# A change to a kernel

A Trainium2 kernel in raw Bass. Each change is traced through the code before it is run; then its result is given, and at the end why.

## The inputs

From the reference program:

~~~python
D_MODEL = 1024
BATCH = 1
SEQ = 1024
DEPTH = 2
DEC_BATCH = 8
DEC_SEQ = 1
PAST_LEN = 2048
PAGE_SIZE = 128
N_MEM = 256
MEM_HEADS = 4
MEM_HD = D_MODEL // MEM_HEADS
FOX_HEADS = 8
FOX_HD = 64
FOX_WIDTH = FOX_HEADS * FOX_HD
Q_BLOCK = 128
POOL_WINDOWS = (2, 4, 8, 16)
POOL_GROUPS = len(POOL_WINDOWS)
POOL_WIDTH = D_MODEL // 2
POOL_GC = POOL_WIDTH // POOL_GROUPS
POOL_BUF = max(POOL_WINDOWS) - 1
SSM_HEADS = 16
SSM_HD = 64
SSM_INNER = SSM_HEADS * SSM_HD
SSM_GROUPS = 2
SSM_STATE = 128
CONV_W = 4
SSM_CHUNK = 128
CONV_CH = SSM_INNER + 2 * SSM_GROUPS * SSM_STATE
GMLP_WIDTH = D_MODEL // 2
GMLP_GROUPS = 4
GMLP_GC = GMLP_WIDTH // GMLP_GROUPS
GMLP_CHUNK = 128
D_FF = -(-8 * D_MODEL // (3 * 256)) * 256
ALPHA = (2 * DEPTH) ** 0.25
BETA = (8 * DEPTH) ** -0.25
LN_EPS = 1e-5
N_AB = (DEPTH + 1) // 2
N_CD = DEPTH // 2
AB_IN = 3 * FOX_WIDTH + FOX_HEADS + POOL_WIDTH
AB_OUT = FOX_WIDTH + POOL_WIDTH
CD_IN = SSM_INNER + CONV_CH + SSM_HEADS + 2 * GMLP_WIDTH
~~~

The reference program's inputs, by name, type and shape:

~~~text
x_prompt: float32 [1, 1024, 1024]
x_sample: float32 [8, 1, 1024]
cache_fox_k: float32 [1, 160, 128, 8, 64]
cache_fox_v: float32 [1, 160, 128, 8, 64]
cache_fox_logf: float32 [1, 160, 128, 8]
state_pool: float32 [1, 8, 15, 512]
state_conv: float32 [1, 8, 3, 1536]
state_ssm: float32 [1, 8, 16, 64, 128]
cache_mem_k: float32 [2, 8, 256, 4, 256]
cache_mem_v: float32 [2, 8, 256, 4, 256]
page_table: int32 [8, 16]
mem_prompt: float32 [1, 256, 1024]
w_in_ab: float32 [1, 1024, 2056]
b_forget: float32 [1, 8]
w_pool: float32 [1, 4, 128, 128]
pool_scale: float32 [1, 512]
w_out_ab: float32 [1, 1024, 1024]
w_in_cd: float32 [1, 1024, 3600]
conv_w: float32 [1, 4, 1536]
conv_b: float32 [1, 1536]
dt_bias: float32 [1, 16]
a_log: float32 [1, 16]
d_skip: float32 [1, 16]
ssm_norm_w: float32 [1, 1024]
gmlp_ln_g: float32 [1, 512]
gmlp_ln_b: float32 [1, 512]
w_spatial: float32 [1, 4, 128, 128]
b_spatial: float32 [1, 4, 128]
w_out_cd: float32 [1, 1536, 1024]
ln_mix_g: float32 [2, 1024]
ln_mix_b: float32 [2, 1024]
w_xq: float32 [2, 1024, 1024]
w_xk: float32 [2, 1024, 1024]
w_xv: float32 [2, 1024, 1024]
w_xo: float32 [2, 1024, 1024]
ln_x_g: float32 [2, 1024]
ln_x_b: float32 [2, 1024]
w_gate: float32 [2, 1024, 2816]
w_up: float32 [2, 1024, 2816]
w_down: float32 [2, 2816, 1024]
ln_ff_g: float32 [2, 1024]
ln_ff_b: float32 [2, 1024]
~~~

## The kernel

This version passes the check below. Parts that the changes do not touch are left out, as marked.

~~~python
from contextlib import ExitStack
import concourse.bass as bass
from concourse import mybir
F32 = mybir.dt.float32
F32R = mybir.dt.float32r
I32 = mybir.dt.int32
ALU = mybir.AluOpType
ACT = mybir.ActivationFunctionType
AX = mybir.AxisListType
RMAX = bass.bass_isa.ReduceOp.max
RADD = bass.bass_isa.ReduceOp.add
ds = bass.ds
P = 128
D = 1024
DC = D // P
SEQ = 1024
NT = SEQ // P
DECB = 8
TOK = SEQ + DECB
# ... lines 20 to 22 left out
ALPHA = (2 * DEPTH) ** 0.25
LN_EPS = 1e-5
BIG = 1e30
FH, FD = 8, 64
FW = FH * FD
PAGE, NPG = 128, 16
# ... lines 29 to 31 left out
NMEM, MH, MD = 256, 4, 256
SH, SD, SN, SG = 16, 64, 128, 2
SI = SH * SD
# ... lines 35 to 40 left out
def hybrid_step(nc, A, O):
    with ExitStack() as ctx:
        sems = {}
        def sem(name):
            if name not in sems:
                sems[name] = ctx.enter_context(nc.semaphore(name))
            return sems[name]
        def sb(name, shape, dt=F32, at=None):
            return (at or ctx).enter_context(nc.sbuf_tensor(name, shape, dt))
# ... lines 50 to 60 left out
        raw_w = sb("raw_w", [P, 2, DC, P])
        under_w = ExitStack()
        beside_halves = sb("beside_halves", [P, 2, DC, P], F32, under_w)
        head_too = sb("head_too", [P, 2, SEQ], F32, under_w)
# ... lines 65 to 93 left out
        dskip = sb("dskip", [P, DC])
# ... lines 95 to 98 left out
        xs_area = ExitStack()
        xs = sb("xs", [P, 2, DC, TOK], F32R, xs_area)
        rest = ExitStack()
# ... lines 102 to 111 left out
        rest = ExitStack()
# ... lines 113 to 115 left out
        rest = ExitStack()
        v_by_sums = sb("v_by_sums", [P, 2, D], F32, rest)
        rest.close()
        rest = ExitStack()
# ... lines 120 to 140 left out
        xs_area = ExitStack()
# ... lines 142 to 152 left out
        vpage = sb("vpage", [P, 4, 2, FW], F32, xs_area)
        s_own = sb("s_own", [P, 2, FW], F32, xs_area)
        dlt_s = sb("dlt_s", [P, 4, DECB], F32, xs_area)
        xs_area.close()
        xs_area = ExitStack()
        mkv = sb("mkv", [P, 4, 2, D], F32, xs_area)
        qbx = sb("qbx", [P, 2, D], F32, xs_area)
        probx = sb("probx", [P, 2, D], F32, xs_area)
        pTx = sb("pTx", [P, 2, 2 * MH, P], F32, xs_area)
        qn_area = ExitStack()
        qn = sb("qn", [DECB, D], F32, qn_area)
        qn_area.close()
        smz = sb("smz", [P, DECB, 2, MH, DECB], F32, xs_area)
        xs_area.close()
        rest = ExitStack()
        sb("beside_xs", [P, 2, DC, TOK], F32R, rest)
        xbc = sb("xbc", [P, 12, TOK], F32, rest)
        acc = sb("acc", [P, 2, TOK], F32, rest)
        work = sb("work", [P, 4, 1024], F32, rest)
        tail = sb("tail", [P, 12, CONVW - 1 + DECB], F32, rest)
        convT = sb("convT", [P, 12, DECB, CONVW - 1], F32, rest)
        acs_n = sb("acs_n", [P, NT, SH], F32, rest)
        ends = sb("ends", [P, SH, NT], F32, rest)
        sdt = sb("sdt", [P, 2, DC, DECB], F32, rest)
        dec_end = sb("dec_end", [P, NT, SH], F32, rest)
        dec_chunk = sb("dec_chunk", [P, SH, NT], F32, rest)
        ys = sb("ys", [P, DC, DECB], F32, rest)
        rest.close()
        rest = ExitStack()
        sb("beside_xs_too", [P, 2, DC, TOK], F32R, rest)
        sb("under_yd", [P, DC, TOK], F32, rest)
        yd_lo = sb("yd_lo", [P, 4, TOK], F32R, rest)
        rest.close()
        b_nat = work[:, 0:2].rearrange("p a (i n) -> p (a i) n", n=2 * SN)
        cbT = work[:, 2:4].rearrange("p g (i n) -> p g i n", n=P)
        xs_area = ExitStack()
        xdt = sb("xdt", [P, NT, SI], F32, xs_area)
# ... lines 190 to 195 stand in the diff
        xs_area = ExitStack()
        gv = sb("gv", [P, 4, TOK], F32, xs_area)
        gu = sb("gu", [P, 4, TOK], F32, xs_area)
        sst = sb("sst", [P, DECB, DC, SN], F32, xs_area)
        xs_area.close()
        xs_area = ExitStack()
        yd_hi = sb("yd_hi", [P, 4, TOK], F32R, xs_area)
        xs_area.close()
        ps = ctx.enter_context(nc.psum_tensor("ps", [P, 8, 512], F32))
# ... lines 205 to 208 left out
        STEPS = {
            "pe": ("colsT_ready", "gate_logits0", "gate_logits1", "gate_logits2", "gate_turned", "qT_ready", "lfT_ready", "gate_sums",
                    "gate_rowsT", "stateT_ready", "ulastT_ready", "s_natT_ready", "u_mapped0", "u_mapped1", "u_mapped2", "u_mapped3", "own_spread", "s_values_ready",
                    "convT_turned", "dt_logits0", "dt_logits1", "dt_logits2", "dt_turned", "dt_sums",
                    "dt_rowsT", "tailT_ready", "s_bcT_ready", "lastT_ready", "wmT_turned", "v_rowT"),
# ... lines 214 to 222 left out
        pe_steps, act_steps, dve_steps, pool_steps = (sem(f"{e}_steps") for e in ("pe", "act", "dve", "pool"))
        marked = {e: 0 for e in STEPS}
        def step(name):
            return next(names.index(name) + 1 for names in STEPS.values() if name in names)
        def mark(name):
            e = next(e for e, names in STEPS.items() if name in names)
            marked[e] += 1
            assert marked[e] == step(name), (name, marked[e])
            return 1
        w_loaded = [sem("w_loaded0"), sem("w_loaded1")]
        hi_ready, lo_ready, tile_done = sem("hi_ready"), sem("lo_ready"), sem("tile_done")
# ... lines 234 to 243 left out
        def load_tile(sp, s, g, src):
            sp.wait_ge(hi_ready, 2 * g - 1 + s)
            sp.wait_ge(lo_ready, 2 * g - 1 + s)
            sp.dma_start(raw_w[:, s], src).then_inc(w_loaded[s], 16)
        def load_pair(sp, g, src0, src1, nk=DC, first=False):
            for s, src in enumerate((src0, src1)):
                if not first:
                    sp.wait_ge(hi_ready, 2 * g - 1 + s)
                    sp.wait_ge(lo_ready, 2 * g - 1 + s)
                sp.dma_start(raw_w[:, s, 0:nk, :], src).then_inc(w_loaded[s], 16)
        def split_hi(act, s, g, first=False):
            act.wait_ge(w_loaded[s], 16 * (g + 1))
            if not first:
                act.wait_ge(tile_done, 2 * g - 1 + s)
            act.copy(spl_w[:, s, 0], raw_w[:, s]).then_inc(hi_ready, 1)
        def split_lo(dve, s, g):
            dve.wait_ge(hi_ready, 2 * g + s + 1)
            dve.tensor_tensor(spl_w[:, s, 1], raw_w[:, s], spl_w[:, s, 0].bitcast(F32),
                              ALU.subtract).then_inc(lo_ready, 1)
        def product_tile(pe, s, g, act_in, nk=DC, n=NB, width=TB, first=False, split=None):
            pe.wait_ge(lo_ready, 2 * g + s + 1)
# ... lines 265 to 275 left out
            mm.then_inc(tile_done, 1)
        def product_pair(pe, g, act_in, split):
            for s in range(2):
                pe.wait_ge(lo_ready, 2 * g + s + 1)
                pe.wait_ge(set_free[s], g)
            for k in range(DC):
                pe.wait_ge(split[0], split[1] + k + 1)
                for s in range(2):
# ... lines 284 to 287 left out
                    if k == DC - 1:
                        mm.then_inc(tile_done, 1)
# ... lines 290 to 297 left out
        G0, G1, at = {}, {}, 0
# ... lines 299 to 303 left out
        COL = {"ln_mix_g": 0, "ln_mix_b": 16, "ln_x_g": 32, "ln_x_b": 48, "ln_ff_g": 64,
# ... lines 305 to 313 left out
        def chain(eng, name):
            s, n = sem(name + "_chain"), chains.setdefault(name, [0])
            def then(ins):
                n[0] += 1
                ins.then_inc(s, 1)
                eng.wait_ge(s, n[0])
            return then
# ... lines 321 to 420 left out
        def sp_stream(sp, name, src, nk=DC, skip=0):
# ... lines 422 to 551 left out
        def act_ab_in(act):
            def evac_to(c0, scale):
                def evac(s, i, g):
                    act.activation(blocks(chunk(proj, c0 + 2 * i + s)), ps_set[s], ACT.Copy,
                                   scale=scale).then_inc(set_free[s], 1)
# ... lines 557 to 655 left out
        def dve_gate_sums(dve):
# ... lines 657 to 659 left out
            within, total = ps[:, 6, 0:n].rearrange("p (n h) -> p h n", h=FH), gate(2, FH)
# ... lines 661 to 782 left out
        def act_pool(act):
# ... lines 784 to 787 left out
            for g in range(4):
# ... lines 789 to 791 left out
                act.activation(proj[:, 12 + g, 0:SEQ], y_ps[g % 2], ACT.Copy,
                               scale=col("pool_scale", g)).then_inc(sem("pool_copied"), 1)
            act.wait_ge(sem("pool_products"), 5)
            for g in range(4):
                ins = act.activation(proj[:, 12 + g, SEQ:TOK], ps[:, 0, DECB * g:DECB * (g + 1)], ACT.Copy,
                                     scale=col("pool_scale", g))
# ... lines 798 to 896 left out
        page_loaded = [sem(f"page_loaded{slot}") for slot in range(4)]
        pages_used = sem("pages_used")
        N_STEP = DECB * NPG // 2
# ... lines 900 to 955 left out
        def dve_sample_softmax(dve):
# ... lines 957 to 959 left out
            past = sc[:, :, :, 0:NPG]
# ... lines 961 to 1020 left out
        def dve_sample_out(dve):
            dve.wait_ge(pe_steps, step("s_values_ready"))
            p_new = ps[:, 7, 128:192].rearrange("p (b c r) -> p r c b", b=DECB, r=2)
            for r in range(2):
                rs = slice(FD * r, FD * (r + 1))
                ins = dve.tensor_tensor(s_new[rs], proj[rs, 8:12, SEQ:TOK], p_new[rs, r], ALU.mult)
# ... lines 1027 to 1154 left out
        def dve_residual(alpha, ln=None, scaled=None):
            def evac(s, i, g):
# ... lines 1157 to 1159 left out
                if scaled:
                    scaled(dve.tensor_tensor(blocks(gated[s]), ps_set[s], blocks(rstd), ALU.mult))
                    ins = dve.tensor_tensor(chunk(x, 2 * i + s), chunk(x, 2 * i + s), gated[s], ALU.add)
                elif alpha:
                    ins = dve.scalar_tensor_tensor(out=xm, in0=xm, scalar=ALPHA, in1=ps_set[s], op0=ALU.mult, op1=ALU.add)
                else:
                    ins = dve.tensor_tensor(xm, xm, ps_set[s], ALU.add)
# ... lines 1167 to 1221 left out
        def act_norm_stats(act, ln):
# ... lines 1223 to 1227 left out
            for t in range(NB):
                act.wait_ge(sem("ln_dve_step"), n + t + 1)
                ins = act.activation(third(sum_sq, t), third(sum_sq, t), ACT.Ln, bias=eps[:, 0:1])
# ... lines 1231 to 1264 left out
        LN_G, LN_B = [], []
# ... lines 1266 to 1465 left out
        def act_cross(act, L):
# ... lines 1467 to 1472 left out
            for i in range(NT + 2):
                if i < NT:
# ... lines 1475 to 1478 left out
                    for h in range(MH):
                        m = MH * (i % 2) + h
                        act.activation(probx[:, i % 2, NMEM * h:NMEM * (h + 1)],
                                       ps[:, 2 * (i % 2) + h // 2, NMEM * (h % 2):NMEM * (h % 2 + 1)], ACT.Exp,
                                       bias=nmax[:, m:m + 1], accum_out=rsum[:, m:m + 1]).then_inc(sem("x_exp"), 1)
# ... lines 1484 to 1499 left out
        def dve_cross(dve, L, hi0):
            N0 = NT * L
            then = chain(dve, "dve")
            def keys(b):
                dve.wait_ge(sem(f"mkv_loaded{b % 4}"), 16 * (3 * L + b // 4 + 1))
                dve.wait_ge(sem(f"q_row_loaded{b % 2}"), 16 * (DECB // 2 * (L + 1) + b // 2 + 1))
                for a in range(2):
                    for h in range(MH):
                        kv = mkv[:, b % 4, a, MD * h:MD * (h + 1)]
                        ins = dve.tensor_tensor_reduce(kv, kv, qbx[:, b % 2, MD * h:MD * (h + 1)], 1.0, 0.0,
# ... lines 1510 to 1544 left out
            for b in range(DECB):
                ins = dve.tensor_tensor(smz[:, b, :, :, b], smx[:, b], smr[:, 3, b].unsqueeze(1).to_broadcast([P, 2, MH]), ALU.mult)
# ... lines 1547 to 1628 left out
        LAST = 3 * DEPTH - 1
# ... lines 1630 to 1638 left out
        def act_last_norm(act):
            act_norm_stats(act, LAST)
            for k in range(DC):
                act.wait_ge(sem("ln_shifted"), DC * LAST + k + 1)
                act.activation(x[:, k], x[:, k], ACT.Identity, bias=cols[:, LN_B[LAST] + k:LN_B[LAST] + k + 1],
                               scale=cols[:, LN_G[LAST] + k:LN_G[LAST] + k + 1]).then_inc(sem("ln_x"), 1)
# ... lines 1645 to 1669 left out
        acs_d = scratch("acs_d", [SH, SEQ])
# ... lines 1671 to 1710 left out
        def act_cd_in(act):
            def spill(name):
                c0, m0, func = SPILL[name]
                def evac(s, i, g):
# ... lines 1715 to 1718 left out
                    act.activation(blocks(acc[:, s]), ps_set[s], func).then_inc(set_free[s], 1)
                    act.wait_ge(set_free[s], g + 1)
                    act.dma_start(spill_d[ds(c0 + 2 * i + s, 1)].rearrange("a p n -> (a p) n"), acc[:, s]).then_inc(spilled[s], 16)
# ... lines 1722 to 1724 left out
            act.copy(convT[:], ps[:, 7, 0:288].rearrange("p (c b j) -> p c b j", c=12, b=DECB)).then_inc(act_steps, mark("convT_ready"))
# ... lines 1726 to 1731 left out
            def conv_out(c, s):
                settle(act, 5 - s)
                act.wait_ge(sem("conv_sum"), c + 1)
                act.activation(chunk(xbc, c), acc[:, s], ACT.Silu).then_inc(sem("conv_done"), 1)
            g0 = G0["cd_xbc"]
            def body(i, first=False):
                for s in range(2):
                    g, c = g0 + i, 2 * i + s
                    split_hi(act, 1 - s, g + s)
                    act.wait_ge(tile_done, 2 * g + s + 1)
                    settle(act, s)
                    act.activation(blocks(chunk(xbc, c)), ps_set[s], ACT.Copy).then_inc(sem("raw_ready"), 1)
# ... lines 1744 to 1748 left out
                    act.activation(blocks(acc[:, s]), ps_set[s], ACT.Identity,
                                   bias=cols[:, ds(COL["conv_b"] + c, 1)],
                                   scale=cols[:, ds(COL["conv_w"] + 36 + c, 1)]).then_inc(set_free[s], 1)
# ... lines 1752 to 1757 left out
        def dve_cd_in(dve):
# ... lines 1759 to 1764 left out
            def taps(s, i, g):
# ... lines 1766 to 1769 left out
                dve.tensor_copy(tail[:, ds(c, 1)].rearrange("p a n -> p (a n)"), raw[:, SEQ - CONVW + 1:TOK]).then_inc(sem("tail_ready"), 1)
                for j in range(1, CONVW):
# ... lines 1772 to 1775 left out
                    dve.scalar_tensor_tensor(out=acc[:, s, j:SEQ], in0=raw[:, 0:SEQ - j], scalar=w, in1=acc[:, s, j:SEQ],
                                             op0=ALU.mult, op1=ALU.add).then_inc(sem("tap_done"), 1)
                    st = convT[:, ds(c, 1), :, CONVW - 1 - j].rearrange("p a b -> p (a b)")
                    dve.scalar_tensor_tensor(out=acc[:, s, SEQ:TOK], in0=st, scalar=w, in1=acc[:, s, SEQ:TOK],
                                             op0=ALU.mult, op1=ALU.add).then_inc(sem("tap_done"), 1)
# ... lines 1781 to 1786 left out
        def dve_dt(dve):
            then = chain(dve, "dve")
            dve.wait_ge(act_steps, step("dt_ln"))
            log1p_fix(dve, then, gate(1, SH), gate(2, SH), gate(3, SH), gate(4, SH))
            then(dve.scalar_tensor_tensor(out=dt_n, in0=dt_n, scalar=0.0, in1=gate(2, SH), op0=ALU.max, op1=ALU.add))
            dve.scalar_tensor_tensor(out=gate(1, SH), in0=dt_n, scalar=-1.0, in1=h_vec[:, 2].unsqueeze(1).to_broadcast([P, NT + 1, SH]),
                                     op0=ALU.mult, op1=ALU.mult).then_inc(dve_steps, mark("da_ready"))
        def dve_dt_sums(dve):
            then = chain(dve, "dve")
            n = NT * SH
            dve.wait_ge(pe_steps, step("dt_sums"))
            dve.tensor_copy(gates[:, 2, 0:n].rearrange("p (h i) -> p h i", h=SH), ps[:, 6, 0:n].rearrange("p (i h) -> p h i", h=SH))
            dve.tensor_copy(ends[:], ps[:, 6, n:2 * n].rearrange("p (i h) -> p h i", h=SH))
            then(dve.tensor_copy(acs_n[:], ps[:, 6, 0:n].rearrange("p (i h) -> p i h", h=SH)))
            dve.tensor_tensor(dec_end[:], ends[:].rearrange("p h i -> p i h"), acs_n[:], ALU.subtract).then_inc(dve_steps, mark("dec_diff"))
        def pe_cd_prep(pe):
            pe.wait_ge(set_free[0], G1["cd_gv"])
            pe.wait_ge(set_free[1], G1["cd_gv"])
            pe.wait_ge(sem("tail_ready"), 12)
            for c in range(12):
                mm = pe.transpose(ps[0:CONVW - 1 + DECB, 3 + c // 4, P * (c % 4):P * (c % 4 + 1)], tail[:, c], ident[:])
            mm.then_inc(pe_steps, mark("tailT_ready"))
            pe.wait_ge(sem("conv_done"), 12)
            pe.wait_ge(set_free[0], G1["cd_gv"])
            for c in range(4):
                mm = pe.transpose(ps[0:DECB, 0, P * c:P * (c + 1)], xbc[:, 8 + c, SEQ:TOK], ident[:])
            mm.then_inc(pe_steps, mark("s_bcT_ready"))
            pe.wait_ge(act_steps, step("dt_token_rows"))
            for q in range(4):
                g, i0 = q // 2, 4 * (q % 2)
                if q >= 2:
                    pe.wait_ge(sem("cb_ready"), q - 1)
                for i in range(i0, i0 + 4):
                    cols_ = slice(P * i, P * (i + 1))
                    mm = pe.matmul(ps[:, 6 + q % 2, P * (i - i0):P * (i - i0 + 1)], xbc[:, 8 + g, cols_], xbc[:, 10 + g, cols_],
# ... lines 1822 to 1824 left out
            for i in range(NT):
# ... lines 1826 to 1833 left out
                mm.then_inc(sem("xT_nat"), 1)
        def act_cd_prep(act):
            act_token_rows(act, "dt", SH)
            act.dma_start(acs_d.rearrange("h (i p) -> (h i) p", p=P), token_rows).then_inc(sem("cd_rows_out"), 16)
            s_decay = gate(4, SH)[0:DECB, NT]
            act.activation(s_decay, gate(1, SH)[0:DECB, NT], ACT.Exp).then_inc(act_steps, mark("s_decay_ready"))
# ... lines 1840 to 1843 left out
            act.wait_ge(dve_steps, step("dec_diff"))
            act.activation(dec_end[:], dec_end[:], ACT.Exp).then_inc(sem("dec_ready"), 1)
            act.activation(dec_chunk[:], ends[:], ACT.Exp).then_inc(sem("dec_ready"), 1)
            act.wait_ge(tile_done, 2 * G1["cd_gv"])
            act.wait_ge(pe_steps, step("tailT_ready"))
            act.copy(ctail[:].rearrange("p (a n) -> p a n", a=3), ps[0:CONVW - 1 + DECB, 3:6, :]).then_inc(act_steps, mark("ctail_ready"))
# ... lines 1850 to 1853 left out
            act.copy(bc_row[:], ps[0:DECB, 0, :]).then_inc(act_steps, mark("s_bc_ready"))
            act.wait_ge(act_steps, step("s_bc_ready"))
            act.dma_start(bc_d, bc_row[:]).then_inc(sem("cd_rows_out"), 16)
            for i in range(NT):
                act.wait_ge(sem("xT_nat"), i + 1)
                act.copy(b_nat[:, i], ps[:, 4 + i % 2, 0:2 * SN]).then_inc(sem("b_nat_ready"), 1)
        def dve_cd_prep(dve):
            for q in range(4):
                g, i0 = q // 2, 4 * (q % 2)
# ... lines 1863 to 1869 stand in the diff
                dve.tensor_tensor(xdt[:, i].rearrange("p (h d) -> p h d", h=SH),
                                  ps[:, b:b + 2, :].rearrange("p a (h d) -> p (a h) d", d=SD),
                                  dt_n[:, i].unsqueeze(2).to_broadcast([P, SH, SD]), ALU.mult).then_inc(sem("xdt_ready"), 1)
        def sp_cd_prep(sp):
            sp.wait_ge(sem("cd_rows_out"), 64)
            for w in range(2):
                for r in range(2):
                    sp.dma_start(sdt[SD * r:SD * (r + 1), w],
                                 sd_d[w].rearrange("(c r) b -> r c b", r=2)[r:r + 1].to_broadcast([SD, DC, DECB])).then_inc(sem("sdt_in"), 16)
            sp.wait_ge(sem("stored"), 16 * N_STORED_CD)
            sp.sem_inc(sem("cd_rows_stored"), 1)
        def pool_states(pool):
# ... lines 1882 to 1884 left out
            for i in range(NT):
                pool.wait_ge(sem("xdt_ready"), i + 1)
                if i >= 2:
                    pool.wait_ge(sem("state_products"), i - 1)
                pool.tensor_tensor(acc[:, i % 2, 0:SI].rearrange("p (h d) -> p h d", h=SH), xdt[:, i].rearrange("p (h d) -> p h d", h=SH),
                                   dec_end[:, i].unsqueeze(2).to_broadcast([P, SH, SD]), ALU.mult).then_inc(sem("weighed"), 1)
        def dve_states(dve):
            then = chain(dve, "dve")
# ... lines 1893 to 1898 stand in the diff
                                           dec_chunk[:, :, i].unsqueeze(2).to_broadcast([P, SH, SD]), ALU.mult))
                dve.wait_ge(sem("state_products"), i + 1)
                b = 4 + 2 * (i % 2)
                src = ps[:, b:b + 2, :].rearrange("p a (h d) -> p (a h) d", d=SD)
                if i:
                    dve.tensor_tensor(h, h, src, ALU.add).then_inc(sem("state_ready"), 1)
                else:
                    dve.tensor_copy(h, src).then_inc(sem("state_ready"), 1)
        def pe_states(pe):
            pe.wait_ge(sem("b_nat_ready"), NT)
            pe.wait_ge(act_steps, step("dt_token_rows"))
            pe.wait_ge(sem("cb_ready"), 4)
            for i in range(NT):
# ... lines 1912 to 1914 left out
                for g in range(SG):
                    mm = pe.matmul(ps[:, 4 + 2 * (i % 2) + g, :], b_nat[:, i, SN * g:SN * (g + 1)], acc[:, i % 2, 512 * g:512 * (g + 1)],
                                   start=True, stop=True)
                mm.then_inc(sem("state_products"), 1)
            pe.wait_ge(sem("state_ready"), NT)
            pe.wait_ge(sem("xdt_ready"), NT)
            for c in range(DC):
                mm = pe.transpose(ps[:, 4 + c // 4, P * (c % 4):P * (c % 4 + 1)], hprev[:, NT - 1, P * c:P * (c + 1)], ident[:])
            mm.then_inc(pe_steps, mark("lastT_ready"))
# ... lines 1924 to 2033 stand in the diff
        first_w = xbc[:, 9, GW:GW + 4]
        first_b = xbc[:, 9, GW + 4:GW + 8]
        s_tmp = xbc[:, 9, GW + 8:GW + 40].rearrange("p (g b) -> p g b", g=4)
        v_row = xbc[0:DECB, 10, 0:GW]
        bcb = flat.rearrange("p (b n) -> p b n", b=DECB)
        rstd, gated = xbc[:, 8], (xbc[:, 9], xbc[:, 10])
        def z_of(c):
            return gu[:, c] if c < 4 else acc[:, c % 2]
        w_out_y = square(A["w_out_cd"][0, 0:SI])
# ... lines 2043 to 2057 stand in the diff
            sp.wait_ge(sem("yd_lo"), 4)
            sp.dma_start(gu[:], spill_d[0:4].rearrange("c p n -> p c n")).then_inc(sem("gmlp_in"), 16)
            sp_stream(sp, "cd_out_d", w_out_d, nk=4, skip=1)
            load_pair(sp, G0["cd_out_y"], *w_out_y(0))
            sp.wait_ge(sem("sst_done"), DECB)
            for c in range(4, DC):
                if c >= 6:
                    sp.wait_ge(sem("y_gated"), c - 1)
                sp.dma_start(z_of(c), spill_d[c]).then_inc(sem(f"row_loaded{c % 2}"), 16)
        def pe_gmlp(pe):
            pe.wait_ge(sem("y_ready"), DC)
# ... lines 2069 to 2083 left out
            for c in range(4):
                mm = pe.transpose(ps[0:DECB, 7, P * c:P * (c + 1)], gv[:, c, SEQ:TOK], ident[:])
# ... lines 2086 to 2093 left out
            for i in range(NT):
                if i + 1 < NT:
                    turn(i + 1)
                pe.wait_ge(sem("v_nat"), i + 1)
                if i >= 2:
                    pe.wait_ge(sem("sg_used"), i - 1)
                for g in range(4):
# ... lines 2101 to 2108 stand in the diff
                    act.wait_ge(sem("g_sq_used"), k - 1)
                act.activation(acc[:, k % 2], gv[:, k], ACT.Square).then_inc(sem("gv_sq"), 1)
            act.wait_ge(sem("g_sq_used"), 4)
            act.activation(blocks(wv[0]), ps_set[0], ACT.Square, scale=1.0 / GW).then_inc(act_steps, mark("g_mean_sq"))
            act.wait_ge(dve_steps, step("g_var"))
            act.activation(wv[1], wv[1], ACT.Sqrt, bias=eps[:, 0:1]).then_inc(act_steps, mark("g_std"))
            for k in range(4):
                act.wait_ge(sem("g_shift"), 1 + k + 1)
                act.activation(gv[:, k], gv[:, k], ACT.Identity, bias=col("gmlp_ln_b", k), scale=col("gmlp_ln_g", k)).then_inc(sem("v_ready"), 1)
            act.wait_ge(pe_steps, step("v_rowT"))
            act.copy(v_row, ps[0:DECB, 7, :]).then_inc(act_steps, mark("v_row_ready"))
            act.wait_ge(act_steps, step("v_row_ready"))
            act.dma_start(O["gmlp_v_sample"][0, :, 0, :], v_row).then_inc(sem("v_row_stored"), 16)
            for i in range(NT):
# ... lines 2123 to 2125 left out
                act.copy(acc[:, i % 2, 0:GW], ps[:, i % 2, :]).then_inc(sem("v_nat"), 1)
        def dve_gmlp(dve):
            then = chain(dve, "dve")
            dve.wait_ge(act_steps, step("g_mean_sq"))
            dve.scalar_tensor_tensor(out=blocks(wv[1]), in0=ps_set[1], scalar=1.0 / GW, in1=blocks(wv[0]),
                                     op0=ALU.mult, op1=ALU.subtract).then_inc(dve_steps, mark("g_var"))
# ... lines 2132 to 2135 left out
            for k in range(4):
                then(dve.tensor_tensor(gv[:, k], gv[:, k], wv[1], ALU.mult))
                dve.wait_ge(sem("g_shift"), 1 + k)
                dve.tensor_tensor(gv[:, k], gv[:, k], wv[2], ALU.add).then_inc(sem("g_shift"), 1)
            dve.wait_ge(pe_steps, step("wmT_turned"))
            dve.tensor_tensor(wmT, ps[:, 6, :].rearrange("p (g n) -> p g n", g=4),
                              causal[:].unsqueeze(1).to_broadcast([P, 4, P]), ALU.mult).then_inc(dve_steps, mark("wmT_ready"))
# ... lines 2143 to 2146 left out
            dve.tensor_tensor(gu[:, :, SEQ:TOK], gu[:, :, SEQ:TOK], s_tmp, ALU.mult).then_inc(sem("yd_ready"), 1)
# ... lines 2148 to 2154 left out
        def act_sample_state(act):
            act.wait_ge(sem("yd_ready"), NT + 1)
            for k in range(4):
                act.copy(yd_hi[:, k], gu[:, k]).then_inc(sem("yd_hi"), 1)
# ... lines 2159 to 2164 left out
            for b in range(DECB):
# ... lines 2166 to 2169 left out
                for c in range(DC):
                    ins = act.activation(acc[:, b % 2, SN * c:SN * (c + 1)], bcb[:, b, SN * (c // 4):SN * (c // 4 + 1)], ACT.Copy,
                                         scale=sdt[:, 0, c, b:b + 1])
                ins.then_inc(sem("outer_ready"), 1)
            store(DECB - 2)
            store(DECB - 1)
        def dve_sample_state(dve):
            then = chain(dve, "dve")
            dve.wait_ge(sem("sdt_in"), 64)
            dve.tensor_tensor(sdt[:, 0], sdt[:, 0], xbc[:, 0:DC, SEQ:TOK], ALU.mult).then_inc(dve_steps, mark("xdt_s"))
            dve.wait_ge(sem("v_row_stored"), 16)
            for k in range(4):
                dve.wait_ge(sem("yd_hi"), k + 1)
                dve.tensor_tensor(yd_lo[:, k], gu[:, k], yd_hi[:, k].bitcast(F32), ALU.subtract).then_inc(sem("yd_lo"), 1)
            dve.wait_ge(sem("sst_in"), 16)
            residual = dve_residual(True)
            for b in range(DECB):
# ... lines 2187 to 2191 left out
                for c in range(DC):
                    ins = dve.scalar_tensor_tensor(out=sst[:, b, c], in0=sst[:, b, c], scalar=sdt[:, 1, c, b:b + 1],
                                                   in1=acc[:, b % 2, SN * c:SN * (c + 1)], op0=ALU.mult, op1=ALU.add)
                then(ins)
                for c in range(DC):
                    ins = dve.tensor_tensor_reduce(acc[:, b % 2, SN * c:SN * (c + 1)], sst[:, b, c],
                                                   bcb[:, b, SN * (2 + c // 4):SN * (3 + c // 4)], 1.0, 0.0, ALU.mult, ALU.add,
                                                   ys[:, c, b:b + 1])
                ins.then_inc(sem("sst_done"), 1)
# ... lines 2201 to 2205 left out
        def dve_gate(dve):
            g0 = G0["cd_out_y"]
            for c in range(DC + 1):
                if c < DC:
                    if c < 4:
                        dve.wait_ge(sem("gmlp_in"), 96)
                    else:
                        dve.wait_ge(sem(f"row_loaded{c % 2}"), 16 * ((FH + SH) // 2 + (c - 4) // 2 + 1))
                    dve.tensor_tensor(xbc[:, c], xbc[:, c], z_of(c), ALU.mult).then_inc(sem("y_gated"), 1)
                if c:
                    dve.wait_ge(sem("xs_hi"), 3 * DC + c)
                    dve.wait_ge(sem("sst_stored"), 16 * DECB)
                    dve.scalar_tensor_tensor(out=xs[:, 1, c - 1], in0=xbc[:, c - 1], scalar=col("ssm_norm_w", c - 1),
                                             in1=xs[:, 0, c - 1].bitcast(F32), op0=ALU.mult, op1=ALU.subtract).then_inc(sem("xs_lo"), 1)
# ... lines 2220 to 2231 left out
            act.wait_ge(tile_done, 2 * G1["cd_out_d"])
# ... lines 2233 to 2244 left out
        def pe_gate(pe):
# ... lines 2246 to 2259 left out
            mm.then_inc(tile_done, 1)
# ... lines 2261 to 2312 left out
        def _(pe):
# ... lines 2314 to 2318 left out
            for L in range(DEPTH):
                if L == 0:
                    pe_stream(pe, "ab_out", xs, split=(sem("xs_lo"), DC))
                else:
# ... lines 2323 to 2329 left out
                    pe_stream(pe, "cd_out_d", (yd_hi, yd_lo), nk=4, split=(sem("yd_lo"), 0))
# ... lines 2331 to 2343 left out
        def _(act):
# ... lines 2345 to 2350 left out
            act_load_c(act, 0)
            act_load_c(act, 1)
            act_pool(act)
            act_attention(act)
            for L in range(DEPTH):
                if L == 0:
                    act_stream(act, "ab_out", act_square(0))
# ... lines 2358 to 2364 stand in the diff
                    act_gate(act)
                    act_stream(act, "cd_out_y", act_square(3), ahead=True)
                act_memory_turn(act, L)
                act_norm_stats(act, 3 * L)
                act_memory(act, L, 3 * L)
                act_xq(act, L)
                act_cross(act, L)
# ... lines 2372 to 2439 left out
~~~

## The check

Each version is built for the chip and then run in the instruction-level simulator with its race detector on. The run must end, and the outputs must be finite and agree with the reference within bounds. A version can fail by a data race, a semaphore race, a deadlock, NaN or inf, wrong values, a read of memory that it has not written, or a refusal by the build. The simulator fills memory that was never written with NaN and refuses most reads of bytes that still belong to an earlier tile. The race detector takes semaphore waits and drains, with what follows from them, as order. Queue order serves between TensorE's matmuls and transposes, except in the row-tile case below; on another engine it does not order a compute instruction's write after an earlier compute instruction's read, whatever the distance. It also counts as data races, when nothing orders them, two engines on one PSUM bank and 32-partition quadrant, reads included; two matmuls from different row tiles of one tiling mode into one bank and quadrant; and two Pool instructions in which different Q7 cores both read or both write the same 16 partitions, the cores being counted from each operand's start partition. A wait on an engine's compute instruction covers its earlier compute instructions. Most reads of SBUF or PSUM bytes last written under another tensor's name are refused, padding included.

## Change 1, to the kernel above

~~~diff
--- before.py
+++ after.py
@@ -190,6 +190,7 @@
         hprev = sb("hprev", [P, NT, SI], F32, xs_area)
         xs_area.close()
         xs_area = ExitStack()
+        under_rows = sb("under_rows", [P, 14, SI], F32, xs_area)
         bc_row = sb("bc_row", [DECB, 2 * SG * SN], F32, xs_area)
         ctail = sb("ctail", [CONVW - 1 + DECB, CCH], F32, xs_area)
         xs_area.close()
@@ -1863,7 +1864,6 @@
                 dve.wait_ge(sem("cb_products"), q + 1)
                 dve.tensor_tensor(cbT[:, g, i0:i0 + 4], ps[:, 6 + q % 2, :].rearrange("p (i n) -> p i n", n=P),
                                   causal[:].unsqueeze(1).to_broadcast([P, 4, P]), ALU.mult).then_inc(sem("cb_ready"), 1)
-            dve.wait_ge(sem("cd_rows_stored"), 1)
             for i in range(NT):
                 dve.wait_ge(sem("xT_nat"), i + 1)
                 b = 2 * (i % 2)
@@ -1893,6 +1893,8 @@
             dve.wait_ge(sem("dec_ready"), 2)
             for i in range(NT):
                 h = hprev[:, i].rearrange("p (h d) -> p h d", h=SH)
+                if i == NT - 2:
+                    dve.wait_ge(sem("cd_rows_stored"), 1)
                 if i:
                     dve.wait_ge(sem("state_ready"), i)
                     then(dve.tensor_tensor(h, hprev[:, i - 1].rearrange("p (h d) -> p h d", h=SH),
@@ -1924,110 +1926,141 @@
         def act_states(act):
             act.wait_ge(pe_steps, step("lastT_ready"))
             act.wait_ge(sem("state_products"), NT)
-            act.copy(work[:, 1], ps[:, 4:6, :].rearrange("p a n -> p (a n)")).then_inc(act_steps, mark("last_ready"))
+            act.copy(hprev[:, NT - 1], ps[:, 4:6, :].rearrange("p a n -> p (a n)")).then_inc(act_steps, mark("last_ready"))
             act.wait_ge(act_steps, step("last_ready"))
             act.dma_start(O["ssm_state_prompt"][0, 0].rearrange("(c r) p n -> (r p) c n", r=2),
-                          work[:, 1].rearrange("p (c n) -> p c n", c=DC)).then_inc(sem("last_stored"), 16)
-        halves = beside_halves[:, :, DC // 2:DC].rearrange("p a k n -> p a (k n)")
-        m_buf = [acc[:, 0, 0:SEQ], acc[:, 1, 0:SEQ], hprev[:, NT - 1], head_too[:, 0]]
-        ce_buf = [xbc[:, 8, 0:SEQ], xbc[:, 9, 0:SEQ], head_too[:, 1], halves]
-        def in_halves(ap, like):
-            return ap.rearrange("p (a n) -> p a n", a=2) if like is halves else ap
-        def ce_block(h, i):
-            ce = ce_buf[h % 4]
-            return ce[:, i // 4, P * (i % 4):P * (i % 4 + 1)] if ce is halves else ce[:, P * i:P * (i + 1)]
-        def tiled(ap):
-            return ap.rearrange("p (i n) -> p i n", n=P)
+                          hprev[:, NT - 1].rearrange("p (c n) -> p c n", c=DC)).then_inc(sem("last_stored"), 16)
+        def in_two(ap):
+            return ap.rearrange("p (a n) -> p a n", a=2)
+        def upper(t):
+            return t[:, :, DC // 2:DC].rearrange("p a k n -> p a (k n)")
+        m_buf = [in_two(head_too[:, 0]), upper(beside_halves), in_two(acc[:, 0, 0:SEQ]), in_two(acc[:, 1, 0:SEQ])]
+        row_buf = [upper(raw_w), in_two(head_too[:, 1]), in_two(work[:, 0]), in_two(work[:, 1])]
+        decay_buf = [xbc[:, 8, 0:SEQ], xbc[:, 9, 0:SEQ]]
+        def block_of(ap, i):
+            return ap[:, i // 4, P * (i % 4):P * (i % 4 + 1)]
+        def diag_ps(c):
+            return ps[:, 4 * (c % 2):4 * (c % 2) + 2, :]
+        def past_ps(c):
+            return ps[:, 4 * (c % 2) + 2:4 * (c % 2) + 4, :]
+        def seg_exp(h):
+            return 3 * (h // 2) + h % 2 + 1
+        def decay_exp(c):
+            return 3 * c + 3
+        def later_tokens(ap):
+            return ap.rearrange("p a n -> p (a n)")[:, P:SEQ]
         def sp_heads(sp):
-            sp.wait_ge(sem("state_products"), NT)
+            g = G0["cd_out_d"]
+            sp.wait_ge(hi_ready, 2 * g + 1)
+            sp.wait_ge(lo_ready, 2 * g + 1)
+            sp.wait_ge(tile_done, 2 * g)
             for h in range(SH):
-                if h == 1:
-                    sp.wait_ge(sem("last_stored"), 16)
-                if h >= 2:
-                    sp.wait_ge(sem("head_exp"), h - 1)
-                    sp.wait_ge(sem("head_diff"), h // 2)
-                sp.dma_start(work[:, h % 2], acs_d[h:h + 1, :].to_broadcast([P, SEQ])).then_inc(sem(f"row_loaded{h % 2}"), 16)
+                if h == 2:
+                    sp.wait_ge(sem("state_products"), NT)
+                if h >= 4:
+                    sp.wait_ge(sem("head_exp"), seg_exp(h - 4))
+                sp.dma_start(row_buf[h % 4], in_two(acs_d[h:h + 1, :].to_broadcast([P, SEQ]))).then_inc(page_loaded[h % 4], 16)
+                if h % 2:
+                    c = h // 2
+                    if c == 0:
+                        sp.wait_ge(sem("xT_nat"), NT)
+                        sp.wait_ge(sem("cb_ready"), 4)
+                    if c >= 2:
+                        sp.wait_ge(sem("y_ready"), c - 1)
+                    for r in range(2):
+                        sp.dma_start(decay_buf[c % 2][SD * r:SD * (r + 1)],
+                                     acs_d[2 * c + r:2 * c + r + 1, :].to_broadcast([SD, SEQ])).then_inc(sem(f"row_loaded{c % 2}"), 16)
+        def on_scalar(h):
+            return h % 2 == 1 or h // 2 % 2 == 0
+        def act_drop(act, h):
+            act.wait_ge(page_loaded[h % 4], 32 * N_STEP // 2 + 16 * (h // 4 + 1))
+            if h == 1:
+                act.wait_ge(lo_ready, 2 * G0["cd_out_d"] + 1)
+            if h >= 4:
+                act.wait_ge(sem("head_products"), h // 2 - 1)
+            elif h >= 2:
+                act.wait_ge(sem("state_products"), NT)
+            for i in range(NT):
+                ins = act.activation(block_of(m_buf[h % 4], i), block_of(row_buf[h % 4], i), ACT.Relu, bias=acs_n[:, i, h:h + 1], scale=-1.0)
+            chain(act, "act")(ins)
+        def act_seg(act, h):
+            if not on_scalar(h):
+                act.wait_ge(sem("head_diff"), h // 4 + 1)
+            act.activation(m_buf[h % 4], m_buf[h % 4], ACT.Exp, scale=-1.0 if on_scalar(h) else 1.0).then_inc(sem("head_exp"), 1)
+        def act_decay(act, c):
+            act.wait_ge(sem(f"row_loaded{c % 2}"), 16 * (FH // 2 + 2 * (c // 2) + 2))
+            act.activation(decay_buf[c % 2], decay_buf[c % 2], ACT.Exp).then_inc(sem("head_exp"), 1)
         def act_heads(act):
-            then = chain(act, "act")
-            def e(h):
-                ce = ce_buf[h % 4]
-                act.wait_ge(sem(f"row_loaded{h % 2}"), 16 * (FH // 2 + h // 2 + 1))
+            for c in range(SH // 2):
+                for h in (2 * c, 2 * c + 1):
+                    if on_scalar(h):
+                        act_drop(act, h)
+                        if h % 2 == 1 and not on_scalar(h - 1):
+                            act_seg(act, h - 1)
+                        act_seg(act, h)
+                act_decay(act, c)
+                if c == 0:
+                    act_states(act)
+        def dve_heads(dve):
+            def diff(h):
+                dve.wait_ge(page_loaded[h % 4], 32 * N_STEP // 2 + 16 * (h // 4 + 1))
                 if h >= 4:
-                    act.wait_ge(sem("head_products"), h - 3)
-                act.activation(ce, in_halves(work[:, h % 2], ce), ACT.Exp).then_inc(sem("head_exp"), 1)
-            def drop(h):
-                act.wait_ge(sem(f"row_loaded{h % 2}"), 16 * (FH // 2 + h // 2 + 1))
-                if h >= 4:
-                    act.wait_ge(sem("head_products"), h - 3)
+                    dve.wait_ge(sem("head_products"), h // 2 - 1)
                 for i in range(NT):
-                    b = slice(P * i, P * (i + 1))
-                    ins = act.activation(m_buf[h % 4][:, b], work[:, h % 2, b], ACT.Relu, bias=acs_n[:, i, h:h + 1], scale=-1.0)
-                then(ins)
-            for c in range(SH // 2):
-                h = 2 * c
-                e(h)
-                drop(h + 1)
-                e(h + 1)
-                act.wait_ge(sem("head_diff"), c + 1)
-                act.activation(m_buf[h % 4], m_buf[h % 4], ACT.Exp).then_inc(sem("head_seg"), 1)
-                act.activation(m_buf[(h + 1) % 4], m_buf[(h + 1) % 4], ACT.Exp, scale=-1.0).then_inc(sem("head_seg"), 1)
-        def dve_heads(dve):
-            dve.wait_ge(sem("state_products"), NT)
-            def diff(h):
-                dve.wait_ge(sem(f"row_loaded{h % 2}"), 16 * (FH // 2 + h // 2 + 1))
-                if h == 2:
-                    dve.wait_ge(pe_steps, step("lastT_ready"))
-                if h >= 4:
-                    dve.wait_ge(sem("head_products"), h - 3)
-                for i in range(NT):
-                    b = slice(P * i, P * (i + 1))
-                    ins = dve.tensor_scalar(m_buf[h % 4][:, b], work[:, h % 2, b], acs_n[:, i, h:h + 1], 0.0,
+                    ins = dve.tensor_scalar(block_of(m_buf[h % 4], i), block_of(row_buf[h % 4], i), acs_n[:, i, h:h + 1], 0.0,
                                             ALU.subtract, ALU.min)
                 ins.then_inc(sem("head_diff"), 1)
-            def decayed(h):
-                ce = ce_buf[h % 4]
-                dve.wait_ge(sem("head_exp"), h + 1)
-                dve.tensor_tensor(ce, ce, in_halves(xbc[:, 10 + h // (SH // SG), 0:SEQ], ce), ALU.mult).then_inc(sem("ce_ready"), 1)
             def masked_in(h):
-                dve.wait_ge(sem("head_seg"), h + 1)
-                dve.tensor_tensor(tiled(m_buf[h % 4]), tiled(m_buf[h % 4]), cbT[:, h // (SH // SG)], ALU.mult).then_inc(sem("m_ready"), 1)
+                dve.wait_ge(sem("head_exp"), seg_exp(h))
+                m = m_buf[h % 4].rearrange("p a (i n) -> p a i n", n=P)
+                dve.tensor_tensor(m, m, cbT[:, h // (SH // SG)].rearrange("p (a i) n -> p a i n", a=2), ALU.mult).then_inc(sem("m_ready"), 1)
+            def past(c):
+                dve.wait_ge(sem("past_products"), c + 1)
+                dve.wait_ge(sem("head_exp"), decay_exp(c))
+                e = decay_buf[c % 2][:, P:SEQ]
+                dve.tensor_tensor(e, e, later_tokens(past_ps(c)), ALU.mult).then_inc(sem("y_part"), 1)
+            def within(c):
+                dve.wait_ge(sem("head_products"), c + 1)
+                dve.scalar_tensor_tensor(out=xbc[:, c, 0:SEQ], in0=xbc[:, c, 0:SEQ], scalar=dskip[:, c:c + 1],
+                                         in1=diag_ps(c).rearrange("p a n -> p (a n)"), op0=ALU.mult, op1=ALU.add).then_inc(sem("y_part"), 1)
             def y(c):
-                dve.wait_ge(sem("head_products"), 2 * c + 2)
-                b = 2 * (c % 4)
-                dve.scalar_tensor_tensor(out=xbc[:, c, 0:SEQ], in0=xbc[:, c, 0:SEQ], scalar=dskip[:, c:c + 1],
-                                         in1=ps[:, b:b + 2, :].rearrange("p a n -> p (a n)"),
-                                         op0=ALU.mult, op1=ALU.add).then_inc(sem("y_ready"), 1)
-            diff(0)
+                dve.wait_ge(sem("y_part"), 2 * c + 2)
+                dve.tensor_tensor(xbc[:, c, P:SEQ], xbc[:, c, P:SEQ], decay_buf[c % 2][:, P:SEQ], ALU.add).then_inc(sem("y_ready"), 1)
             for c in range(SH // 2):
-                decayed(2 * c)
-                decayed(2 * c + 1)
                 masked_in(2 * c)
-                if c + 1 < SH // 2:
+                if c + 1 < SH // 2 and not on_scalar(2 * c + 2):
+                    if c == 0:
+                        dve.wait_ge(sem("state_products"), NT)
                     diff(2 * c + 2)
+                if c:
+                    within(c - 1)
                 masked_in(2 * c + 1)
                 if c:
                     y(c - 1)
+                past(c)
+            within(SH // 2 - 1)
             y(SH // 2 - 1)
         def pe_heads(pe):
+            def past(c):
+                if c == 1:
+                    pe.wait_ge(act_steps, step("last_ready"))
+                if c >= 2:
+                    pe.wait_ge(sem("y_ready"), c - 1)
+                for i in range(1, NT):
+                    mm = pe.matmul(block_of(past_ps(c), i), hprev[:, i - 1, P * c:P * (c + 1)],
+                                   xbc[:, 10 + 2 * c // (SH // SG), P * i:P * (i + 1)], start=True, stop=True)
+                mm.then_inc(sem("past_products"), 1)
+            past(0)
             for c in range(SH // 2):
-                if c == 2:
-                    pe.wait_ge(act_steps, step("last_ready"))
-                if c >= 4:
-                    pe.wait_ge(sem("y_ready"), c - 3)
-                pe.wait_ge(sem("ce_ready"), 2 * c + 2)
                 pe.wait_ge(sem("m_ready"), 2 * c + 2)
-                def of(i, h):
-                    return ps[SD * (h % 2):SD * (h % 2 + 1), 2 * (c % 4) + i // 4, P * (i % 4):P * (i % 4 + 1)]
                 for i in range(NT):
-                    for h in (2 * c, 2 * c + 1):
-                        mm = pe.matmul(of(i, h), xdt[:, i, SD * h:SD * (h + 1)], m_buf[h % 4][:, P * i:P * (i + 1)],
-                                       start=True, stop=(i == 0))
-                    if i:
-                        for h in (2 * c, 2 * c + 1):
-                            mm = pe.matmul(of(i, h), hprev[:, i - 1, SD * h:SD * (h + 1)], ce_block(h, i),
-                                           start=False, stop=True)
-                            if i == NT - 1:
-                                mm.then_inc(sem("head_products"), 1)
+                    for r in range(2):
+                        h = 2 * c + r
+                        mm = pe.matmul(block_of(diag_ps(c)[SD * r:SD * (r + 1)], i), xdt[:, i, SD * h:SD * (h + 1)],
+                                       block_of(m_buf[h % 4], i), start=True, stop=True)
+                mm.then_inc(sem("head_products"), 1)
+                if c + 1 < SH // 2:
+                    past(c + 1)
         w_sp = xbc[:, 9, 0:GW].rearrange("p (g n) -> p g n", g=4)
         wmT = xbc[:, 8, 0:GW].rearrange("p (g n) -> p g n", g=4)
         b_sp = xbc[:, 8, GW:2 * GW].rearrange("p (g n) -> p g n", g=4)
@@ -2043,15 +2076,17 @@
         w_out_d = square(A["w_out_cd"][0, SI:SI + GW])
         gv_in = [sem("gv_in0"), sem("gv_in1")]
         def sp_gmlp(sp):
-            sp.wait_ge(sem("head_products"), SH)
+            sp.wait_ge(sem("head_products"), SH // 2)
             for k in range(2):
                 sp.dma_start(gv[:, 2 * k:2 * k + 2], spill_d[12 + 2 * k:14 + 2 * k].rearrange("c p n -> p c n")).then_inc(gv_in[k], 16)
             sp.dma_start(gu[:], spill_d[8:12].rearrange("c p n -> p c n")).then_inc(sem("gmlp_in"), 16)
+            sp.wait_ge(sem("y_ready"), DC)
             sp.dma_start(w_sp, A["w_spatial"][0].rearrange("g t s -> t g s")).then_inc(sem("gmlp_in"), 16)
             sp.dma_start(b_sp.rearrange("p g n -> p (g n)"), A["b_spatial"][0].rearrange("g n -> (g n)").unsqueeze(0).to_broadcast([P, GW])).then_inc(sem("gmlp_in"), 16)
             with nc.allow_non_contiguous_dma(reason="8 values"):
                 sp.dma_start(first_w, A["w_spatial"][0, :, 0, 0:1].rearrange("g a -> a g").to_broadcast([P, 4])).then_inc(sem("gmlp_in"), 16)
                 sp.dma_start(first_b, A["b_spatial"][0, :, 0:1].rearrange("g a -> a g").to_broadcast([P, 4])).then_inc(sem("gmlp_in"), 16)
+            sp.wait_ge(sem("last_stored"), 16)
             sp.dma_start(sst[:].rearrange("p b c n -> p (b c) n"), A["state_ssm"][0].rearrange("b (c r) p n -> (r p) (b c) n", r=2)).then_inc(sem("sst_in"), 16)
             sp.wait_ge(sem("g_shift"), 1 + 4)
             sp.dma_start(bcb, bc_d.rearrange("b n -> (b n)").unsqueeze(0).to_broadcast([P, DECB * GW])).then_inc(sem("bcb_in"), 16)
@@ -2101,8 +2136,7 @@
                     mm = pe.matmul(ps[:, 4 + i % 2, P * g:P * (g + 1)], acc[:, i % 2, P * g:P * (g + 1)], wmT[:, g], start=True, stop=True)
                 mm.then_inc(sem("sg_ready"), 1)
         def act_gmlp(act):
-            act.wait_ge(sem("m_ready"), SH)
-            act.wait_ge(sem("head_products"), SH)
+            act.wait_ge(sem("head_products"), SH // 2)
             for k in range(4):
                 act.wait_ge(gv_in[k // 2], 16)
                 if k >= 2:
@@ -2358,7 +2392,6 @@
                 else:
                     act_cd_in(act)
                     act_cd_prep(act)
-                    act_states(act)
                     act_heads(act)
                     act_gmlp(act)
                     act_sample_state(act)
~~~

### Trace

1. Hunks in order.
 - Area: `under_rows` [P,14,1024] goes below `bc_row` and `ctail`.
 - `dve_cd_prep`: the `cd_rows_stored` wait leaves the `xdt` loop.
 - `dve_states`: that wait returns at `i == NT - 2`.
 - Heads: `act_states` copies to `hprev[:, 7]`; new `m_buf`, `row_buf`, `decay_buf`; PSUM banks from `diag_ps` and `past_ps`; rows count on `page_loaded`, decays on `row_loaded`; new `past_products` and `y_part`; `head_seg` and `ce_ready` go; `head_products` counts pairs.
 - `sp_gmlp`: waits 8 products, then `y_ready`, then `last_stored` before `sst`.
 - `act_gmlp`: `m_ready` wait removed.
 - Main stream: `act_states` is now called inside `act_heads`.

2. Area bytes per partition. `xdt` is 0..32768 and `hprev` 32768..65536. `under_rows` takes 14*4096 = 57344, `bc_row` 57344..59392, `ctail` 59392..65536. `hprev[:, 6]` starts at 32768+24576 = 57344. The rows therefore lie exactly on `hprev` 6 and 7, inside the 66048 bytes of `xs`.

3. Does an early `xdt` or `hprev` write hit the rows? `xdt[0..7]` and `hprev[0..5]` end at 57344. The write of `hprev[:, 6]` at i = 6 follows `dve.wait_ge(sem("cd_rows_stored"), 1)`, which SP raises after `cd_rows_out` 64 and `stored`. The older `xs` contents were read by PE products before the transposes that raise `xT_nat`; that wait covers PE's earlier instructions. The rows themselves are written after `tile_done` 2*G1["cd_gv"]. No overlap is unordered.

4. Did the removed wait protect `acc` for Pool? It rested on row stores, not on `spilled`, and Pool's own opening lines are left out. Nothing printed ties the spills to the moved wait.

5. Weight buffers. `split_hi` writes all of `spl_w[:, s, 0]`; the declaration of `spl_w` is left out, and `beside_halves` and `head_too` appear to lie on its slots 0 and 1. SP waits `hi_ready` and `lo_ready` 2g+1 and `tile_done` 2g before row 0. `act_drop(1)` waits `lo_ready` 2g+1, so a whole-slot split of slot 0 precedes the upper-half writes. `act_drop(0)` is behind `page_loaded[0]`, hence behind `tile_done` 2g.

6. Row 0 also uses the upper half of `raw_w`. The `cd_out_d` loads have `nk=4`, so they write the lower half. A later split reads the whole slot, including finite rows under the same name; ACT has consumed row 12 by then, and `nk=4` products ignore those weights. Later `raw_w` loads that write the upper half wait on splits that follow the heads on ACT.

7. `page_loaded` base: N_STEP = 64, so 32*64//2 = 1024 per slot. The page loads are left out; with 128 uses over four slots and two DMAs each, 32*32 = 1024 is consistent. Within the heads, slot h%4 has one load in flight, because row h+4 waits `head_exp` for h.

8. `head_exp` order on ACT: seg0=1, seg1=2, decay0=3, then drop3, seg2=4, seg3=5, decay1=6. `seg_exp(2)` = 4, `seg_exp(3)` = 5 and `decay_exp(1)` = 6 agree. Heads 2, 6, 10, 14 use DVE `diff`; their waits h//4+1 are 1, 2, 3, 4. Row 6 waits `head_exp` 4, which follows `head_diff` 1, so DVE's read of row 2 is covered.

9. `row_loaded` has base 64 per parity. Decay c=0 waits 16*(4+2) = 96, c=2 waits 128, c=6 waits 192. `dve_gate` expects 16*12 before its first row, which matches. Decay c=2 loads only after `y_ready` 1, so counts cannot mix.

10. Reused SBUF. `work[:, 0:2]` is `b_nat`; SP waits `state_products` 8 before row 2. `acc` was read by state products; `act_drop(3)` and `diff(2)` both follow `state_products` 8. `xbc` 8 and 9 are overwritten after `xT_nat` 8 and `cb_ready` 4. For h >= 4, the reuse of `m_buf` waits h//2-1: head 4 waits 1, head 7 waits 2, head 15 waits 6, each the pair holding h-4.

11. PSUM. past(0) uses banks 2–3, after `xdt_ready` 8 freed them; diag(0) uses 0–1. past(1) waits `last_ready`, then uses 6–7, whose state reads are covered by `state_ready` 8; diag(1) uses 4–5, read by `act_states`. past(2) waits `y_ready` 1, which follows DVE's reads of 0–3. past(7) waits `y_ready` 6, so y(5) is done. The two diagonal outputs differ in column tile and quadrants and have K = 128; each is a complete group. Block 0 of the past bank is unwritten, and `later_tokens` starts at P.

12. DVE by hand. c=0: masked 0, diff 2, masked 1, past 0 (`y_part` 1). c=1: masked 2, within 0 (2), masked 3, y(0) needing 2, past 1 (3). c=2: masked 4, diff 6, within 1 (4), masked 5, y(1) needing 4. The end gives past 7 = 15, within 7 = 16, y(7) needing 16. These waits also order the in-place reads on DVE, which the Trainium skill says program order alone does not make safe.

13. Could SP block the cycle? Decay c=2 waits y(0), which needs rows 0–3 only. Then row 6 loads, diff 6 runs, and y(1) releases decay c=3 after row 7 was issued. At c=0, decay 0 is issued before SP waits `state_products`, and ACT reaches `act_states` after decay 0. PE produced `lastT_ready` before past(0). Every wait has an earlier producer.

14. Values: D*x + diagonal + exp(acs)*(state·C) equals the former sum, since the decay is a factor per head and token. Partition halves of the decay carry heads 2c and 2c+1, as do the columns of `hprev`. Each DVE operation has one PSUM input.

15. Afterwards. `gv` and `gu` (0..33024) overwrite `xdt` and 256 bytes of `hprev[0]` after `head_products` 8, which covers past(7) on PE. `w_sp` and `b_sp` in `xbc` wait `y_ready` 8. `sst` (33024..65792) waits `last_stored`. `act_gmlp` writes `acc` after `head_products` 8, which follows the masked multiplies.

16. No fault is found. The riskiest new access is the write of `hprev[:, 6]` over `bc_row`, closed by `cd_rows_stored` at i = 6; the left-out page count behind 1024 is the main remainder. The forecast is a pass.

Verdict before the run: it passes the check (chance of passing: 83 in 100).

### Result

The version passed the check. It also gave the right result on a Trainium2 chip.

## Why change 1 passed

A near version produced NaN or inf:

~~~text
NonfiniteError: dt.float32@work_set:[[4096, 128], [1, 128]]_acted has 232 nonfinite elements, 1.416015625%
~~~

From that version to this one (the hunks that bear on the fault; 4 others are left out):

~~~diff
--- before.py
+++ after.py
@@ -1977,7 +1979,13 @@
             if h >= 4:
                 act.wait_ge(sem("head_products"), h // 2 - 1)
+            elif h >= 2:
+                act.wait_ge(sem("state_products"), NT)
             for i in range(NT):
-                ins = act.activation(block_of(m_buf[h % 4], i), block_of(row_buf[h % 4], i), ACT.Exp, bias=acs_neg[:, i, h:h + 1])
-            ins.then_inc(sem("head_exp"), 1)
+                ins = act.activation(block_of(m_buf[h % 4], i), block_of(row_buf[h % 4], i), ACT.Relu, bias=acs_n[:, i, h:h + 1], scale=-1.0)
+            chain(act, "act")(ins)
+        def act_seg(act, h):
+            if not on_scalar(h):
+                act.wait_ge(sem("head_diff"), h // 4 + 1)
+            act.activation(m_buf[h % 4], m_buf[h % 4], ACT.Exp, scale=-1.0 if on_scalar(h) else 1.0).then_inc(sem("head_exp"), 1)
         def act_decay(act, c):
             act.wait_ge(sem(f"row_loaded{c % 2}"), 16 * (FH // 2 + 2 * (c // 2) + 2))
@@ -1985,17 +1993,26 @@
         def act_heads(act):
             for c in range(SH // 2):
-                act_seg(act, 2 * c)
-                act_seg(act, 2 * c + 1)
+                for h in (2 * c, 2 * c + 1):
+                    if on_scalar(h):
+                        act_drop(act, h)
+                        if h % 2 == 1 and not on_scalar(h - 1):
+                            act_seg(act, h - 1)
+                        act_seg(act, h)
                 act_decay(act, c)
                 if c == 0:
                     act_states(act)
         def dve_heads(dve):
-            then = chain(dve, "dve")
+            def diff(h):
+                dve.wait_ge(page_loaded[h % 4], 32 * N_STEP // 2 + 16 * (h // 4 + 1))
+                if h >= 4:
+                    dve.wait_ge(sem("head_products"), h // 2 - 1)
+                for i in range(NT):
+                    ins = dve.tensor_scalar(block_of(m_buf[h % 4], i), block_of(row_buf[h % 4], i), acs_n[:, i, h:h + 1], 0.0,
+                                            ALU.subtract, ALU.min)
+                ins.then_inc(sem("head_diff"), 1)
             def masked_in(h):
                 dve.wait_ge(sem("head_exp"), seg_exp(h))
                 m = m_buf[h % 4].rearrange("p a (i n) -> p a i n", n=P)
-                dve.scalar_tensor_tensor(out=m, in0=m, scalar=1.0,
-                                         in1=cbT[:, h // (SH // SG)].rearrange("p (a i) n -> p a i n", a=2),
-                                         op0=ALU.min, op1=ALU.mult).then_inc(sem("m_ready"), 1)
+                dve.tensor_tensor(m, m, cbT[:, h // (SH // SG)].rearrange("p (a i) n -> p a i n", a=2), ALU.mult).then_inc(sem("m_ready"), 1)
             def past(c):
                 dve.wait_ge(sem("past_products"), c + 1)
~~~

The place most easily broken is the exponential in the segment factors. `acs_n` holds running sums from the `dt` path. For a key token later than the query token, `row - acs_n` can be large and positive.

In this version the difference is bounded before the exponential. `ACT.Relu` with `scale=-1.0` gives max(acs_n − row, 0), and `act_seg` negates it. Heads 2, 6, 10 and 14 use `ALU.subtract, ALU.min` with 0.0, then a plain `ACT.Exp`. Both arguments are at most 0, so the result is at most 1.

The near version applied `ACT.Exp` to the raw difference and bounded it only afterwards, with `op0=ALU.min` and `scalar=1.0` in `masked_in`. The message reports 232 nonfinite elements. That is 1.416 % of 16384, one 128 by 128 block, at a partition stride of 4096. `work` has that stride, so the instruction is likely an activation reading the row of a head with h % 4 of 2 or 3.

The deciding rule comes from the check and the message: inf on the way fails, even if a later minimum would remove it. No chip result is given for the near version.

The trace in hindsight. Steps 2, 3 and 8 to 13 decided it, and their byte and semaphore counts recompute. One step contains a false phrase: step 14, "Each DVE operation has one PSUM input". `diff`, `masked_in` and `y` have none; `within` and `past` have one, so the true bound is at most one.

Step 14 also checked only the algebra of the decay. The range of the exponent, which the near version broke, was never asked about.

Steps 5 and 7 rested on left-out lines: the placement of `spl_w`, and the page loads behind 1024. Step 4 left Pool's opening lines open. The pass shows that none of these fails the check.

To carry over. When a change rearranges a masked exponential of cumulative-sum differences, check that the argument is bounded before the exponential; a minimum applied afterwards comes too late for a check that refuses inf on the way.
